# A change to a kernel

A Trainium2 kernel in Tile. Each change is traced through the code before it is run; then its result is given, and at the end why.

## The inputs

From the reference program:

~~~python
D_MODEL = 1024
BATCH = 1
SEQ = 256
DEPTH = 2
CHUNK = 64
N_MIXERS = 2
N_CONV_LAYERS = (DEPTH + 1) // 2
N_RET_LAYERS = DEPTH // 2
CONV_WIDTH = 31
RET_HEADS = 4
RET_QK_DIM = D_MODEL
RET_V_DIM = 2 * D_MODEL
RET_HEAD_QK = RET_QK_DIM // RET_HEADS
RET_HEAD_V = RET_V_DIM // RET_HEADS
ROPE_BASE = 10000.0
N_GROUPS = 4
EXPERTS_PER_GROUP = 8
N_EXPERTS = N_GROUPS * EXPERTS_PER_GROUP
TOP_K_IN_GROUP = 2
EXPERT_FF = D_MODEL // 2
DEEPNORM_ALPHA = (2.0 * DEPTH) ** 0.25
DEEPNORM_BETA = (8.0 * DEPTH) ** -0.25
LN_EPS = 1e-5
kernel_name = "hybrid_conv_retention_hmoe_deepnorm"
_drawn_inputs = setup_inputs
def setup_inputs(seed: int = 0) -> dict:
    key = jax.random.key(seed)
    ks = jax.random.split(key, 26)
    D, F = D_MODEL, EXPERT_FF
    nrm = jax.random.normal
    f32 = jnp.float32
    x = nrm(ks[0], (BATCH, SEQ, D), f32)
    offset = jax.random.randint(ks[1], (BATCH, 1), 0, 4096, dtype=jnp.int32)
    positions = (offset + jnp.arange(SEQ, dtype=jnp.int32)[None, :]).astype(jnp.int32)
    Lc, Lr = N_CONV_LAYERS, N_RET_LAYERS
    return {
        "x": x,
        "positions": positions,
        "conv_w_pw1": nrm(ks[2], (Lc, D, 2 * D), f32) * D ** -0.5,
        "conv_b_pw1": nrm(ks[3], (Lc, 2 * D), f32) * 0.02,
        "conv_w_dw": nrm(ks[4], (Lc, CONV_WIDTH, D), f32) * CONV_WIDTH ** -0.5,
        "conv_b_dw": nrm(ks[5], (Lc, D), f32) * 0.02,
        "conv_ln_g": 1.0 + 0.05 * nrm(ks[6], (Lc, D), f32),
        "conv_ln_b": nrm(ks[7], (Lc, D), f32) * 0.02,
        "conv_w_pw2": nrm(ks[8], (Lc, D, D), f32) * D ** -0.5 * DEEPNORM_BETA,
        "conv_b_pw2": nrm(ks[9], (Lc, D), f32) * 0.02,
        "ret_w_qkvg": nrm(ks[10], (Lr, D, 2 * RET_QK_DIM + 2 * RET_V_DIM), f32) * D ** -0.5,
        "ret_gn_g": 1.0 + 0.05 * nrm(ks[11], (Lr, RET_V_DIM), f32),
        "ret_gn_b": nrm(ks[12], (Lr, RET_V_DIM), f32) * 0.02,
        "ret_w_o": nrm(ks[13], (Lr, RET_V_DIM, D), f32) * RET_V_DIM ** -0.5 * DEEPNORM_BETA,
        "ln1_g": 1.0 + 0.05 * nrm(ks[14], (DEPTH, D), f32),
        "ln1_b": nrm(ks[15], (DEPTH, D), f32) * 0.02,
        "ln2_g": 1.0 + 0.05 * nrm(ks[16], (DEPTH, D), f32),
        "ln2_b": nrm(ks[17], (DEPTH, D), f32) * 0.02,
        "moe_w_grp": nrm(ks[18], (DEPTH, D, N_GROUPS), f32) * D ** -0.5,
        "moe_b_grp": nrm(ks[19], (DEPTH, N_GROUPS), f32) * 0.01,
        "moe_w_route": nrm(ks[20], (DEPTH, D, N_EXPERTS), f32) * D ** -0.5,
        "moe_b_route": nrm(ks[21], (DEPTH, N_EXPERTS), f32) * 0.01,
        "moe_w_gate": nrm(ks[22], (DEPTH, N_EXPERTS, D, F), f32) * D ** -0.5,
        "moe_w_up": nrm(ks[23], (DEPTH, N_EXPERTS, D, F), f32) * D ** -0.5,
        "moe_w_down": nrm(ks[24], (DEPTH, N_EXPERTS, F, D), f32) * F ** -0.5 * DEEPNORM_BETA,
    }
def setup_inputs(seed=0):
    import zlib
    import numpy as np
    out = dict(_drawn_inputs(seed))
    spreads = {}
    factors = {'conv_b_pw1': 5.773,
     'conv_b_dw': 4.317,
     'conv_ln_g': 3.234,
     'conv_ln_b': 6.319,
     'conv_b_pw2': 3.246,
     'ret_gn_g': 4.44,
     'ret_gn_b': 8.0,
     'moe_b_grp': 8.0,
     'moe_b_route': 6.7}
    for name, (base, spread) in spreads.items():
        noise = np.random.default_rng([zlib.crc32(name.encode()), seed]).standard_normal(out[name].shape)
        drawn = base * np.exp(spread * noise) if base else spread * noise
        out[name] = __import__('jax').numpy.asarray(drawn.astype(out[name].dtype))
    for name, factor in factors.items():
        out[name] = (out[name] * factor).astype(out[name].dtype)
    return out
~~~

## The kernel

This version passes the check below. Parts that the changes do not touch are left out, as marked.

~~~python
import math
from collections import deque
from contextlib import ExitStack
import concourse.bass as bass
import concourse.tile as tile
from concourse import mybir
from concourse.masks import make_identity
from concourse._compat import with_exitstack
F32 = mybir.dt.float32
F32R = mybir.dt.float32r
BF = mybir.dt.bfloat16
I32 = mybir.dt.int32
AF = mybir.ActivationFunctionType
OP = mybir.AluOpType
AX = mybir.AxisListType
P = 128
D = 1024
T = 256
KT = 8
DEPTH = 2
NE = 32
FF = 512
CAP = 64
CW = 31
NH = 4
VD = 2048
ALPHA = (2.0 * DEPTH) ** 0.25
EPS = 1e-5
RING = 10
T4 = 9
SPLIT = 4
WARM = [11, 8, 8, 10, 22, 3, 14, 2]
YB = 2
TAPS_PE = [2, 2, 2, 2, 2, 2, 2, 14]
TAPS_POOL = [11, 12, 11, 8, 12, 11, 12, 7]
NCC = 262
GT = 5
DG = 4
GATED_AT = 12
DKN = 384
class Weights:
    def __init__(self, nc, ringp, splitp, pieces):
        self.nc, self.ringp, self.splitp, self.pieces = nc, ringp, splitp, pieces
        self.loaded = 0
        self.tiles, self.parts = {}, {}
        self.order = [2 * i + j for i, (_, sp) in enumerate(pieces) if sp for j in range(2)]
        self.nsplit = 0
        self.nused = 0
        self.at = 0
        self.between = []
        self.stop = len(pieces)
    def load(self, n=1):
        for _ in range(n):
# ... lines 54 to 56 left out
            t = self.ringp.tile([P, 2048], F32, tag="ring", name=f"w{self.loaded}")
# ... lines 58 to 68 left out
    def ahead(self, n, pool=False):
        while self.nsplit - self.nused < n and self.nsplit < len(self.order):
            u = self.order[self.nsplit]
            i, j = divmod(u, 2)
            if i >= min(self.loaded, self.stop):
                return
            w = self.tiles[i][:, 2 * j:2 * j + 2]
            hi = self.splitp.tile([P, 2, 512], F32R, tag="hi", name=f"h{u}")
            lo = self.splitp.tile([P, 2, 512], F32R, tag="lo", name=f"l{u}")
            self.nc.scalar.activation(hi, w, AF.Copy)
            (self.nc.gpsimd if pool else self.nc.vector).tensor_tensor(lo, w, hi.bitcast(F32), op=OP.subtract)
            self.parts[u] = (hi, lo)
            self.nsplit += 1
            if j:
                self.tiles.pop(i)
                self.load()
    def half(self):
        u = self.order[self.nused]
        self.nused += 1
        self.at = u // 2 + 1
        return self.parts.pop(u)
    def take(self):
        i = self.at
        self.at += 1
        return self.tiles.pop(i)
def col_pieces(w, cols, rows, split):
    v = w.rearrange("(k p) f -> p k f", p=P)
    return [(v[:, 4 * r:4 * r + 4, 512 * c:512 * c + 512], split) for c, r in zip(cols, rows)]
@with_exitstack
def trunk(ctx, tc, a, out):
    nc = tc.nc
    ET = mybir.EngineType
    V, S, G, PE = nc.vector, nc.scalar, nc.gpsimd, nc.tensor
    ctx.enter_context(tc.manual_schedule(engines={ET.PE, ET.Activation, ET.DVE, ET.Pool}))
    consts = ctx.enter_context(tc.tile_pool(name="consts", bufs=1))
    ringp = ctx.enter_context(tc.tile_pool(name="ring", bufs=RING))
    splitp = ctx.enter_context(tc.tile_pool(name="split", bufs=SPLIT))
    small = ctx.enter_context(tc.tile_pool(name="small", bufs=2))
    handp = ctx.enter_context(tc.tile_pool(name="hand", bufs=4))
    psum = ctx.enter_context(tc.tile_pool(name="psum", bufs=2, space=bass.MemoryType.PSUM))
    def acc1(name):
        return psum.tile([P, 512], F32, tag="acc", name=name, bufs=4)
    def hand(name, dt):
        return handp.tile([P, 4, T], dt, tag="hd", name=name)
    def sm1(name, dt=F32):
        return psum.tile([P, 512], dt, tag="sm", name=name, bufs=4)
    pieces = []
    pw1 = a["conv_w_pw1"][0].rearrange("(k p) f -> p k f", p=P)
    for c in range(KT):
        pieces.append(([pw1[:, :, g * D + c * P:g * D + c * P + P] for g in (1, 0)], False))
    pieces += col_pieces(a["conv_w_pw2"][0], [0, 1, 0, 1], [0, 0, 1, 1], True)
    def moe_pieces(L):
        wg = a["moe_w_gate"][L].rearrange("e (p k) f -> e p k f", k=KT)
        wu = a["moe_w_up"][L].rearrange("e (p k) f -> e p k f", k=KT)
        wd = a["moe_w_down"][L].rearrange("e (p k) f -> e p k f", k=4)
        o = []
        for e in range(NE):
            for j in range(2):
                o.append((wg[e, :, 4 * j:4 * j + 4, :], True))
                o.append((wu[e, :, 4 * j:4 * j + 4, :], True))
                if 0 < e < NE - 1:
                    o.append((wd[e - 1, :, 2 * j:2 * j + 2, :], False))
        return o + [(wd[e, :, 2 * j:2 * j + 2, :], False) for e in (NE - 2, NE - 1) for j in range(2)]
    pieces += moe_pieces(0)
    ends = [len(pieces)]
    pieces += col_pieces(a["ret_w_qkvg"][0], [c for c in range(12) for _ in range(2)], [0, 1] * 12, True)
    pieces += col_pieces(a["ret_w_o"][0], [0, 1] * 4, [0, 0, 1, 1, 2, 2, 3, 3], True)
    pieces += moe_pieces(1)
    ends.append(len(pieces))
    W = Weights(nc, ringp, splitp, pieces)
    cur = consts.tile([P, 2, D], F32, name="cur")
    cstk = ExitStack()
    cp = cstk.enter_context(tc.tile_pool(name="conv", bufs=1))
    pt = cp.tile([P, KT, 36], F32, name="pt")
    S.dma_start(pt, a["conv_par"])
    xT = cp.tile([P, KT, T], F32, tag="xTt", name="xT")
    def load_x(q):
        nc.sync.dma_start(xT[:, 4 * q:4 * q + 4], a["xT"][:, 4 * q:4 * q + 4])
    load_x(0)
    W.between.append(lambda: load_x(1))
    W.load(3)
    for tt in range(2):
        nc.sync.dma_start(cur[:, tt], a["x"][0, tt * P:(tt + 1) * P, :])
    cc = consts.tile([P, NCC], F32, name="cc")
    nc.sync.dma_start(cc, a["cc"])
    wrt = consts.tile([P, DEPTH, KT, 36], F32, name="wrt")
    nc.sync.dma_start(wrt, a["router_w"])
    brt = consts.tile([1, DEPTH, 36], F32, name="brt")
# ... lines 157 to 159 left out
    slot = cc[:, 257:258]
# ... lines 161 to 163 left out
    onesb = consts.tile([P, P], BF, name="onesb")
    V.memset(onesb, 1.0)
    def warm(n):
        ps = sm1("warm").rearrange("p (a b) -> p a b", a=4)
        for _ in range(n):
            PE.matmul(ps, onesb, onesb[:, None, :].to_broadcast([P, 4, P]), start=True, stop=True)
    warm(WARM[0])
    ident = consts.tile([P, P], F32, name="ident")
    make_identity(nc, ident)
    identb = consts.tile([P, P], BF, name="identb")
    G.tensor_copy(identb, ident)
    onesf = consts.tile([P, P], F32, name="onesf")
    G.memset(onesf, 1.0)
    epsc = consts.tile([P, 1], F32, name="epsc")
    G.memset(epsc, EPS)
    hpi = consts.tile([P, 1], F32, name="hpi")
    G.memset(hpi, math.pi / 2)
    triub = consts.tile([P, P], BF, name="triub")
    cosT = consts.tile([P, T], F32, name="cosT")
    sinT = consts.tile([P, T], F32, name="sinT")
    def row_bcast(src, n):
        return bass.AP(tensor=src.tensor, offset=src.offset, ap=[[0, P], [1, n]])
    def load_ln(pool, which, L, tag="ln"):
        t = pool.tile([P, 2, D], F32, tag=tag, name=f"{which}{L}")
        nc.sync.dma_start(t[:, 0], row_bcast(a[which + "_g"][L], D))
        nc.sync.dma_start(t[:, 1], row_bcast(a[which + "_b"][L], D))
        return t[:, 0], t[:, 1]
    def layer_stats(tt, halves, name):
        st = small.tile([P, 2, 6], F32, tag="bst", name=name + "st")
        for n in range(2):
            V.bn_stats(st[:, n], halves[n])
        mv = small.tile([P, 2], F32, tag="mv", name=name + "mv")
        V.bn_aggr(mv, st)
        std = small.tile([P, 1], F32, tag="std", name=name + "sd")
        S.activation(std, mv[:, 1:2], AF.Sqrt, bias=epsc)
        return mv, std
    def layer_norm(tt, halves, g, b, st):
        mv, std = st
        r = small.tile([P, 1], F32, tag="rst", name=f"r{tt}")
        for n in range(2):
            hs = slice(n * 512, (n + 1) * 512)
            V.scalar_tensor_tensor(cur[:, tt, hs], halves[n], mv[:, 0:1], g[:, hs], op0=OP.subtract, op1=OP.mult)
            if n == 0:
                V.reciprocal(r, std)
        for n in range(2):
            hs = slice(n * 512, (n + 1) * 512)
            V.scalar_tensor_tensor(cur[:, tt, hs], cur[:, tt, hs], r, b[:, hs], op0=OP.mult, op1=OP.add)
    def preload(f):
        t = small.tile([P, 1], F32, tag="pre", name="pre")
        S.activation(t, epsc, f)
    def transposes(tt, evac):
        v = cur[:, tt].rearrange("t (k p) -> t k p", p=P)
        for q in range(2):
            ps = sm1(f"tr{tt}{q}").rearrange("p (a b) -> p a b", a=4)
            for k in range(4):
                PE.transpose(ps[:, k], v[:, q * 4 + k], ident)
            evac(ps, tt, q)
    def rotary_tables(rp):
        if True:
            big = rp.tile([P, 2, D], F32, tag="ln", name="rot")
# ... lines 224 to 232 left out
            def top(v, bits):
                m, ex = math.frexp(v)
                return math.ldexp(math.floor(m * 2.0 ** bits) / 2.0 ** bits, ex)
# ... lines 236 to 242 left out
            def rnd(o, i, m):
                nc.gpsimd.tensor_scalar(o, i, m, None, op0=OP.add)
                nc.gpsimd.tensor_scalar(o, o, m, None, op0=OP.subtract)
            def sub(part, c):
                nc.gpsimd.tensor_scalar(tmp, part, c, None, op0=OP.mult)
                nc.gpsimd.tensor_tensor(ang, ang, tmp, op=OP.subtract)
# ... lines 249 to 265 left out
            def finish():
                nc.scalar.activation(sinT, ang, AF.Sin)
                nc.scalar.activation(tmp, ang, AF.Abs)
                nc.scalar.activation(cosT, tmp, AF.Sin, bias=hpi, scale=-1.0)
            return finish
    mark = {}
    def conv(front):
        bp2 = cp.tile([P, D], F32, name="bp2")
        nc.sync.dma_start(bp2, row_bcast(a["conv_b_pw2"][0], D))
        lg, lb = load_ln(cp, "ln1", 0)
        h = cp.tile([P, KT, T + CW - 1], F32, tag="h", name="h")
        G.memset(h[:, :, 0:CW - 1], 0.0)
        cv = cp.tile([P, KT, T], F32, name="cv")
        shift = cp.tile([P, T], F32, name="shift")
        dgs, sums, gps, ws, sqs, pws = {}, {}, {}, {}, {}, {}
        stat = sm1("stat")
        def taps(c):
            a, b = TAPS_PE[c], TAPS_PE[c] + TAPS_POOL[c]
            return range(a), range(a, b), range(b, CW)
        def tap(c, k):
            return h[:, c, k:k + T], pt[:, c, k:k + 1]
        def diags(c):
            n = TAPS_PE[c]
            dgs[c] = cp.tile([P, n, P], F32, tag=f"dg{n}", bufs=DG if n < 6 else 1, name=f"dg{c}")
            for k in range(n):
                if c < DG or c == KT - 1:
                    V.tensor_scalar(dgs[c][:, k], ident, pt[:, c, k:k + 1], None, op0=OP.mult)
                else:
                    S.activation(dgs[c][:, k], ident, AF.Copy, scale=pt[:, c, k:k + 1])
        def pointwise(c):
            w = W.take()
            ps = sm1(f"pw1_{c}").rearrange("p (a b) -> p a b", a=2)
            for g in range(2):
                for kt in range(KT):
                    PE.matmul(ps[:, 1 - g], w[:, g, kt], xT[:, kt], start=kt == 0, stop=kt == KT - 1)
                    if g == 0 and kt == 5 and c:
                        pe_taps(c - 1)
            W.load()
            pws[c] = ps
        def sigmoid(c):
            sg = cp.tile([P, T], F32, tag="sg", name=f"sg{c}", bufs=2)
            S.activation(sg, pws[c][:, 1], AF.Sigmoid, bias=pt[:, c, 35:36])
            return sg
        def gated(c, sg):
            ps = pws.pop(c)
            V.scalar_tensor_tensor(h[:, c, CW - 1:], ps[:, 0], pt[:, c, 34:35], sg, op0=OP.add, op1=OP.mult)
        def pe_taps(c):
            sums[c] = (acc1(f"dwa{c}"), acc1(f"dwb{c}"))
            n = TAPS_PE[c]
            for k in range(n):
                PE.matmul(sums[c][0][:, :T], dgs[c][:, k], tap(c, k)[0], start=k == 0, stop=k == n - 1,
                          skip_group_check=True)
        def side_taps(c, lo, hi):
            for k in list(taps(c)[1])[lo:hi]:
                src, wk = tap(c, k)
                if c not in gps:
                    gps[c] = cp.tile([P, T], F32, tag="gp", name=f"gp{c}", bufs=2)
                    S.activation(gps[c], src, AF.Identity, bias=pt[:, c, 31:32], scale=wk)
                else:
                    t = cp.tile([P, T], F32, tag="gt", name=f"gt{c}_{k}", bufs=GT)
                    S.activation(t, src, AF.Copy, scale=wk)
                    G.tensor_tensor(gps[c], gps[c], t, op=OP.add)
        def main_taps(c, lo, hi):
            for i, k in list(enumerate(taps(c)[2]))[lo:hi]:
                src, wk = tap(c, k)
                o = sums[c][1 if i < 2 else 1 - i % 2][:, :T]
                if i:
                    V.scalar_tensor_tensor(o, src, wk, o, op0=OP.mult, op1=OP.add)
                elif c > 1:
                    V.scalar_tensor_tensor(o, src, wk, shift, op0=OP.mult, op1=OP.add)
                else:
                    V.tensor_scalar(o, src, wk, None, op0=OP.mult)
        def merge(c, part):
            V.tensor_tensor(cv[:, c], sums[c][1 - part][:, :T], cv[:, c] if part else gps[c], op=OP.add)
        def square(c):
            sqs[c] = cp.tile([P, T], F32, tag="sq", name=f"sq{c}", bufs=2)
            S.activation(sqs[c], cv[:, c], AF.Square)
        def stats(c):
            for tt in range(2):
                for i, src in enumerate((cv[:, c], sqs[c])):
                    at = tt * 2 + i
                    PE.matmul(stat[:, at:at + 1], src[:, tt * P:(tt + 1) * P], onesf[:, 0:1],
                              start=c == 0 and at == 0, stop=c == KT - 1, skip_group_check=True)
        def residual(tt):
            for n in range(2):
                PE.matmul(accs[tt][n], ident, cur[:, tt, n * 512:(n + 1) * 512], start=True, stop=False)
# ... lines 352 to 391 left out
        W.ahead(4, pool=True)
        accs = [[acc1(f"pw2_{tt}{n}") for n in range(2)] for tt in range(2)]
# ... lines 394 to 401 left out
        st = small.tile([P, 2, 2], F32, tag="cst", name="cst")
        V.tensor_scalar(st, stat[:, 0:4].rearrange("p (a b) -> p a b", a=2), 1.0 / D, None, op0=OP.mult)
        var = small.tile([P, 2, 2], F32, tag="cst", name="cvar")
# ... lines 405 to 410 left out
        dg = cp.tile([P, 2, 2, P], F32, name="dgs")
        rows = sm1("rows").rearrange("p (i t) -> p i t", i=2)
        for i in (1, 0):
            for tt in range(2):
                V.tensor_scalar(dg[:, i, tt], ident, st[:, tt, i:i + 1], None, op0=OP.mult)
                PE.matmul(rows[:, i, tt * P:(tt + 1) * P], onesf, dg[:, i, tt], start=True, stop=True)
        mr = cp.tile([P, T], F32, tag="sg", name="mr", bufs=2)
        S.activation(mr, rows[:, 0], AF.Copy)
        residual(1)
        sh = cp.tile([P, KT, T], F32R, tag="xTt", name="sh")
        sl = cp.tile([P, KT, T + CW - 1], F32R, tag="h", name="sl")[:, :, 0:T]
        def split(c):
            S.activation(sh[:, c], cv[:, c], AF.Copy)
            V.tensor_tensor(sl[:, c], cv[:, c], sh[:, c].bitcast(F32), op=OP.subtract)
        def scaled(c):
            V.tensor_tensor(cv[:, c], cv[:, c], rows[:, 1], op=OP.mult)
            (V if c < 2 else G).tensor_tensor(cv[:, c], cv[:, c], mr, op=OP.add)
        for c in range(3):
            scaled(c)
# ... lines 430 to 435 left out
        split(KT - 1)
        project(lambda kt: sh[:, kt], lambda kt: sl[:, kt], 2, accs)
        norms(accs, lg, lb, "lnc", front)
        cstk.close()
    def norms(accs, lg, lb, name, front, ahead=2):
        preload(AF.Sqrt)
        st = [layer_stats(0, accs[0], f"{name}0")]
        W.ahead(ahead, pool=True)
        layer_norm(0, accs[0], lg, lb, st[0])
        front(0)
        st.append(layer_stats(1, accs[1], f"{name}1"))
        layer_norm(1, accs[1], lg, lb, st[1])
        front(1)
    def halves(tt):
        return [cur[:, tt, n * 512:(n + 1) * 512] for n in range(2)]
    def project(sh, sl, nk, accs, before=None, fresh=None):
        def mm(w, kq, j, n, tts, ks):
            hi, lo = w
            for tt in tts:
                ts = slice(tt * P, (tt + 1) * P)
                o = accs[tt][n]
                for k in ks:
                    kt = kq * 4 + j * 2 + k
                    l = kt == nk * 4 - 1
                    PE.matmul(o, sh(kt)[:, ts], hi[:, k], start=tt == fresh and kt == 0, stop=False)
                    PE.matmul(o, sh(kt)[:, ts], lo[:, k], start=False, stop=False)
                    PE.matmul(o, sl(kt)[:, ts], hi[:, k], start=False, stop=l)
        both = range(2)
        for kq in range(nk):
            if before:
                before(kq)
            if kq == 0:
                w = [[W.half() for j in both] for n in both]
                for n in both:
                    mm(w[n][0], kq, 0, n, both, [0])
                mm(w[0][0], kq, 0, 0, both, [1])
                W.ahead(1)
                mm(w[0][1], kq, 1, 0, both, both)
                W.ahead(2)
                mm(w[1][0], kq, 0, 1, both, [1])
                W.ahead(3)
                mm(w[1][1], kq, 1, 1, both, both)
                W.ahead(4)
            elif kq < nk - 1:
                for n in both:
                    for j in both:
                        mm(W.half(), kq, j, n, both, both)
                        W.ahead(4)
            else:
                w = [[W.half() for j in both] for n in both]
                for tt in both:
                    for n in both:
                        for j in both:
                            mm(w[n][j], kq, j, n, [tt], both)
    def ret_front():
        x = [[hand(f"x{p}{q}", F32R) for q in range(2)] for p in "hl"]
        ps0 = {}
        def low(ps, tt, q):
            ts = slice(tt * P, (tt + 1) * P)
            V.tensor_tensor(x[1][q][:, :, ts], ps, x[0][q][:, :, ts].bitcast(F32), op=OP.subtract)
        def evac(ps, tt, q):
            S.activation(x[0][q][:, :, tt * P:(tt + 1) * P], ps, AF.Copy)
            if tt == 0:
                ps0[q] = ps
            else:
                low(ps0[q], 0, q)
                low(ps, tt, q)
        def front(tt):
            transposes(tt, evac)
            warm(WARM[6 + tt])
        mark["x"] = x
        return front
    def retention(front):
        x = mark["x"]
        def xh(kt):
            return x[0][kt // 4][:, kt % 4]
        def xl(kt):
            return x[1][kt // 4][:, kt % 4]
        with tc.tile_pool(name="ret", bufs=1) as rp:
            for tt in range(2):
                G.tensor_scalar(cur[:, tt], cur[:, tt], ALPHA, None, op0=OP.mult)
            def t4(name, dt=F32):
                return rp.tile([P, 2, 512], dt, tag="t4", bufs=T4, name=name)
            qk = [t4(f"qk{h}").rearrange("p a (b t) -> p (a b) t", t=T) for h in range(NH)]
            dms, gns, vv, gg, yh, yl = {}, {}, {}, {}, {}, {}
            def load_head(h):
                dms[h] = rp.tile([P, DKN], F32, tag="dm", name=f"dm{h}", bufs=2)
                nc.sync.dma_start(dms[h], a["decay"][h])
            def load_gn(h):
                gns[h] = rp.tile([P, 2, 512], F32, tag="gn", name=f"gn{h}", bufs=2)
                hs = slice(h * 512, (h + 1) * 512)
                nc.sync.dma_start(gns[h][:, 0], row_bcast(a["ret_gn_g"][0, hs], 512))
                nc.sync.dma_start(gns[h][:, 1], row_bcast(a["ret_gn_b"][0, hs], 512))
            def qk_chunk(c):
# ... lines 530 to 542 left out
                for i in range(2):
                    v, o = ps[i], qk[(c % 2) * 2 + i][:, c // 2 * 2:c // 2 * 2 + 2]
                    t1 = rp.tile([P, 2, T], F32, tag="on", bufs=2, name=f"ro{c}{i}")
# ... lines 546 to 549 left out
            def vg_half(ps, half):
                for j in range(2):
                    hi, lo = W.half()
                    for k in range(2):
                        kt = half * 4 + j * 2 + k
                        for tt in range(2):
                            ts = slice(tt * P, (tt + 1) * P)
                            PE.matmul(ps[tt], xh(kt)[:, ts], hi[:, k], start=kt == 0, stop=False)
                            PE.matmul(ps[tt], xh(kt)[:, ts], lo[:, k], start=False, stop=False)
                            PE.matmul(ps[tt], xl(kt)[:, ts], hi[:, k], start=False, stop=kt == KT - 1)
                    W.ahead(4)
            def scores(h):
                p = rp.tile([P, DKN], F32, tag="pT", name=f"pT{h}", bufs=2)
                ps = sm1(f"sc{h}")
                for jt in range(2):
                    js = slice(jt * P, (jt + 1) * P)
                    o = ps[:, 0:T] if jt == 0 else ps[:, T:T + P]
                    for d2 in range(2):
                        PE.matmul(o, qk[h][:, 2 + d2, js], qk[h][:, d2, jt * P:T], start=d2 == 0, stop=d2 == 1)
                V.tensor_tensor(p, ps[:, :DKN], dms[h], op=OP.mult)
                if h + 2 < NH:
                    load_head(h + 2)
                return p
            def attend(h, p):
                gg[h] = t4(f"gg{h}")
                for it in range(2):
# ... lines 576 to 579 left out
                    st = small.tile([P, 6], F32, tag="ost", name=f"ost{h}{it}")
                    V.bn_stats(st, po)
                    mv = small.tile([P, 2], F32, tag="mv", name=f"omv{h}{it}")
                    V.bn_aggr(mv, st)
                    std = small.tile([P, 1], F32, tag="std", name=f"osd{h}{it}")
# ... lines 585 to 587 left out
                    r = small.tile([P, 1], F32, tag="rst", name=f"or{h}{it}")
# ... lines 589 to 592 left out
            def gate(h, ps):
                for tt in range(2):
                    sg = rp.tile([P, 512], F32, tag="on", bufs=2, name=f"sg{h}{tt}")
                    S.activation(sg, ps[tt], AF.Silu)
                    V.tensor_tensor(gg[h][:, tt], gg[h][:, tt], sg, op=OP.mult)
            def y_tiles(h):
                yh[h], yl[h] = [t4(f"y{p}{h}", F32R).rearrange("p a (b t) -> p (a b) t", t=T) for p in "hl"]
                for tt in range(2):
                    ps = sm1(f"yt{h}{tt}").rearrange("p (a b) -> p a b", a=4)
                    for k in range(4):
                        PE.transpose(ps[:, k], gg[h][:, tt, k * P:(k + 1) * P], ident)
                    ts = slice(tt * P, (tt + 1) * P)
                    S.activation(yh[h][:, :, ts], ps, AF.Copy)
                    V.tensor_tensor(yl[h][:, :, ts], ps, yh[h][:, :, ts].bitcast(F32), op=OP.subtract)
# ... lines 607 to 612 left out
            for c in range(4, 12):
                ps = [acc1(f"vg{c}{tt}") for tt in range(2)]
                vg_half(ps, 0)
                if 0 <= c - 6 < NH:
# ... lines 617 to 622 left out
                if c < 8:
                    vv[c - 4] = t4(f"vv{c - 4}")
                    for tt in range(2):
                        S.activation(vv[c - 4][:, tt], ps[tt], AF.Copy)
                else:
                    gate(c - 8, ps)
            lg, lb = [hand(f"ln1{n}", F32).rearrange("p a t -> p (a t)") for n in "gb"]
            nc.sync.dma_start(lg, row_bcast(a["ln1_g"][1], D))
            nc.sync.dma_start(lb, row_bcast(a["ln1_b"][1], D))
            accs = [[acc1(f"wo_{tt}{n}") for n in range(2)] for tt in range(2)]
            for n in range(2):
                PE.matmul(accs[1][n], ident, cur[:, 1, n * 512:(n + 1) * 512], start=True, stop=False)
            def before(kq):
                if kq in (1, 2):
                    y_tiles(kq + 1)
            project(lambda kt: yh[kt // 4][:, kt % 4], lambda kt: yl[kt // 4][:, kt % 4], NH, accs, before, fresh=0)
            preload(AF.Sqrt)
            rows = halves(0)
            for n in range(2):
                V.tensor_tensor(rows[n], accs[0][n], rows[n], op=OP.add)
            norms([rows, accs[1]], lg, lb, "lnr", front)
    def moe_front(L):
        xT = [hand(f"xr{L}{q}", F32) for q in range(2)]
        lgp = sm1("lg")[:, 0:72].rearrange("p (a b) -> p a b", a=2)
        def evac(ps, tt, q):
            o = xT[q][:, :, tt * P:(tt + 1) * P]
            if tt and q:
                V.tensor_copy(o, ps)
            else:
                S.activation(o, ps, AF.Copy)
        def front(tt):
            PE.matmul(lgp[:, tt], onesf[0:1, :], brt[0:1, L], start=True, stop=False, skip_group_check=True)
            transposes(tt, evac)
            ts = slice(tt * P, (tt + 1) * P)
            for kt in range(KT):
                PE.matmul(lgp[:, tt], xT[kt // 4][:, kt % 4, ts], wrt[:, L, kt], start=False, stop=kt == KT - 1,
                          skip_group_check=True)
            warm(WARM[3 + tt])
        mark["lg"] = lgp
        return front
    def moe(L, next_front):
        lgp = mark["lg"]
        with tc.tile_pool(name=f"moe{L}", bufs=1) as mp:
            x1h = mp.tile([P, 2, KT, P], F32R, name="x1h")
            x1l = mp.tile([P, 2, KT, P], F32R, name="x1l")
            comb = mp.tile([P, 2, NE], F32, name="comb")
            posm = mp.tile([P, 2, NE], F32, name="posm")
            posT = mp.tile([NE, T], BF, name="posT")
            flag = mp.tile([1, 1], I32, name="flag")
            with tc.tile_pool(name=f"exp{L}", bufs=1) as ep, tc.tile_pool(name=f"route{L}", bufs=1) as rp:
                for tt in range(2):
                    v = cur[:, tt].rearrange("t (p k) -> t p k", k=KT)
                    hv = x1h[:, tt].rearrange("t k p -> t p k")
                    lv = x1l[:, tt].rearrange("t k p -> t p k")
                    S.activation(hv, v, AF.Copy)
                    G.tensor_tensor(lv, v, hv.bitcast(F32), op=OP.subtract)
                route(L, rp, lgp, comb, posm, posT, flag)
                fin = experts(L, ep, x1h, x1l, comb, posm, posT, flag, mp)
            lg, lb = mark["ln2"]
            norms(fin, lg, lb, f"lnm{L}", next_front(), 4)
    def route(L, rp, lgp, comb, posm, posT, flag):
        lg = lgp
        def t2(n, name):
            return rp.tile([P, 2, n], F32, name=name) if n > 1 else rp.tile([P, 2], F32, name=name)
        def bc(x, n):
            return x[:, :, None].to_broadcast([P, 2, n])
        def first_max(x, n, name, is_first=OP.is_equal):
            m = t2(1, name + "m")
            V.tensor_reduce(m, x, op=OP.max, axis=AX.X)
            eq = t2(n, name + "e")
            V.tensor_tensor(eq, x, bc(m, n), op=OP.is_equal)
            V.scalar_tensor_tensor(eq, eq, -64.0, iota[:, None, :n].to_broadcast([P, 2, n]), op0=OP.mult, op1=OP.add)
            f = t2(1, name + "f")
            V.tensor_reduce(f, eq, op=OP.min, axis=AX.X)
            V.tensor_tensor(eq, eq, bc(f, n), op=is_first)
            return m, eq
        gm, goh = first_max(lg[:, :, 0:4], 4, "g", OP.not_equal)
        me = t2(32, "me")
        V.scalar_tensor_tensor(me.rearrange("p t (g e) -> p t g e", g=4),
                               goh[:, :, :, None].to_broadcast([P, 2, 4, 8]), -1.0e30,
                               lg[:, :, 4:36].rearrange("p t (g e) -> p t g e", g=4), op0=OP.mult, op1=OP.add)
        gs = t2(4, "gs")
        V.tensor_tensor(gs, lg[:, :, 0:4], bc(gm, 4), op=OP.subtract)
        S.activation(gs, gs, AF.Exp)
        W.ahead(4, pool=True)
        m1, oh1 = first_max(me, 32, "a")
        V.scalar_tensor_tensor(me, oh1, -2.0e30, me, op0=OP.mult, op1=OP.add)
        m2, oh2 = first_max(me, 32, "b")
        mb = rp.tile([P, 2, NE], BF, name="maskb")
        V.tensor_tensor(mb, oh1, oh2, op=OP.add)
        mask = t2(32, "mask")
        V.tensor_tensor(mask, oh1, oh2, op=OP.add)
# ... lines 715 to 718 left out
        V.tensor_tensor(m2, m2, m1, op=OP.subtract)
        ex = t2(1, "ex")
        S.activation(ex, m2, AF.Exp)
        V.scalar_tensor_tensor(posm, pp, 1.0, mask, op0=OP.add, op1=OP.mult)
        def rest():
# ... lines 724 to 732 left out
            posb = rp.tile([P, 2, NE], BF, name="posb")
            V.tensor_copy(posb, posm)
            over = rp.tile([P, 2, NE], BF, name="over")
            V.tensor_scalar(over, posm, CAP + 1.0, None, op0=OP.is_ge)
            def turned():
                pt = sm1("posT", BF)
                for tt in range(2):
                    PE.transpose(pt[:NE, tt * P:(tt + 1) * P], posb[:, tt], identb)
                fp = sm1("flag")
                PE.matmul(fp[:1, 0:64], onesb[:, 0:1], over.rearrange("p a b -> p (a b)"), start=True, stop=True)
                V.tensor_copy(posT, pt[:NE, :T])
                ff = rp.tile([1, 1], F32, name="ff")
                V.tensor_reduce(ff, fp[:1, 0:64], op=OP.add, axis=AX.X)
                V.tensor_copy(flag, ff)
            return turned
        mark["rest"] = rest
    def experts(L, ep, x1h, x1l, comb, posm, posT, flag, mp):
        xg, gsl, hs, s0, ys, ohs, gus, wds = {}, {}, {}, {}, {}, {}, {}, {}
        def one_hots(pr):
            o = ep.tile([P, 2, 2, CAP], F32R, tag="oh", name=f"oh{pr}", bufs=2)
            V.tensor_tensor(o, iota1[:, None, None, :CAP].to_broadcast([P, 2, 2, CAP]),
                            posm[:, :, 2 * pr:2 * pr + 2, None].to_broadcast([P, 2, 2, CAP]), op=OP.is_equal)
            ohs[pr] = o
        def gather(pr):
            o = ohs[pr]
            x = ep.tile([P, KT, 2, 2 * CAP], F32R, tag="xg", name=f"xg{pr}", bufs=2)
            for q in range(4):
                ps = sm1(f"gp{pr}{q}").rearrange("p (k e h c) -> p k e h c", k=2, e=2, h=2)
                for k in range(2):
                    for h, src in enumerate((x1h, x1l)):
                        for tt in range(2):
                            PE.matmul(ps[:, k, :, h], src[:, tt, q * 2 + k], o[:, tt], start=tt == 0, stop=tt == 1)
                S.activation(x[:, q * 2:q * 2 + 2], ps.rearrange("p k e h c -> p k e (h c)"), AF.Copy)
            xg[pr] = x
        def slot_gates(pr):
            e, o = 2 * pr, ohs[pr]
            gp = sm1(f"gs{pr}")
            for j in range(2):
                for tt in range(2):
                    PE.matmul(gp[:CAP, j:j + 1], o[:, tt, j].bitcast(F32), comb[:, tt, e + j:e + j + 1],
                              start=tt == 0, stop=tt == 1)
            g = ep.tile([CAP, 2], F32, tag="gsl", name=f"gsl{pr}", bufs=2)
            V.tensor_copy(g, gp[:CAP, 0:2])
            gsl[pr] = g
        def gate_up(e, i):
            j, m = divmod(i, 2)
            if i == 0:
                gus[e] = [acc1(f"gu{e}{m}") for m in range(2)]
            for b in range(2):
                hi, lo = W.half()
                for k in range(2):
                    kt = j * 4 + b * 2 + k
                    l = xg[e // 2][:, kt, e % 2]
                    PE.matmul(gus[e][m], l, hi[:, k], start=kt == 0, stop=False)
                    PE.matmul(gus[e][m], l, lo[:, k], start=False, stop=kt == KT - 1)
                if i < 3 or b == 0:
                    W.ahead(4)
        def hidden(e):
            ps = gus.pop(e)
            gl = ep.tile([CAP, 2, 512], F32, tag="gl", name=f"gl{e}")
            gu = ep.tile([CAP, 2, 512], F32, tag="gus", name=f"gus{e}")
            for m in range(2):
                S.activation(gl[:, m], ps[m][CAP:P], AF.Copy)
                V.tensor_tensor(gu[:, m], ps[m][0:CAP], gl[:, m], op=OP.add)
            S.activation(gl[:, 0], gu[:, 0], AF.Silu)
            h = ep.tile([CAP, 4, P], F32, tag="h", name=f"h{e}", bufs=2)
            V.scalar_tensor_tensor(h.rearrange("s k p -> s p k"), gl[:, 0].rearrange("s (p k) -> s p k", k=4),
                                   gsl[e // 2][:, e % 2:e % 2 + 1], gu[:, 1].rearrange("s (p k) -> s p k", k=4),
                                   op0=OP.mult, op1=OP.mult)
            hs[e] = h
            W.ahead(4)
        def turn(e):
            h = hs[e]
            p = sm1(f"hT{e}")[:, 0:256].rearrange("p (k c) -> p k c", k=4)
            for k in range(4):
                PE.transpose(p[:, k], h[:, k], ident[:CAP, :CAP])
            hs[e] = ep.tile([P, 4, CAP], F32, tag="h32", name=f"h32{e}", bufs=2)
            S.activation(hs[e], p, AF.Copy)
        def down(e, kt):
            pr, j = e // 2, e % 2
            if j == 0 and kt == 0:
                ys[pr] = [acc1(f"y{pr}{n}") for n in range(2)]
            if kt % 2 == 0:
                wds[e] = W.take()
            for n in range(2):
                PE.matmul(ys[pr][n][j * CAP:(j + 1) * CAP], hs[e][:, kt], wds[e][:, kt % 2, n * 512:(n + 1) * 512],
                          start=kt == 0, stop=kt == 3)
            if kt % 2:
                W.load()
            if kt == 3:
                hs.pop(e)
        def spread(pr):
            sp = sm1(f"sp{pr}")
            for j in range(2):
                e = 2 * pr + j
                PE.matmul(sp[j * CAP:(j + 1) * CAP, :T], identb[:NE, e:e + 1].to_broadcast([NE, CAP]), posT,
                          start=True, stop=True)
            s = ep.tile([P, T], F32R, tag="s0", name=f"s0{pr}", bufs=2)
            V.tensor_scalar(s, sp[:, :T], slot, None, op0=OP.is_equal)
            yh, yl = [hand(f"y{p}{pr}", F32R).rearrange("p a t -> p (a t)").rearrange("p (n c) -> p n c", n=2) for p in "hl"]
            for n in range(2):
                S.activation(yh[:, n], ys[pr][n], AF.Copy)
                V.tensor_tensor(yl[:, n], ys[pr][n], yh[:, n].bitcast(F32), op=OP.subtract)
            s0[pr], ys[pr] = s, (yh, yl)
        def scatter(pr, fin=None):
            for tt in range(2):
                for n in range(2):
                    ps = fin[tt][n] if fin else sm1(f"sc{pr}{tt}{n}")
                    for i in range(2):
                        PE.matmul(ps, s0[pr][:, tt * P:(tt + 1) * P], ys[pr][i][:, n], start=not fin and i == 0,
                                  stop=i == 1)
                    if not fin:
                        o = halves(tt)[n]
                        V.tensor_tensor(o, ps, o, op=OP.add)
        W.stop = ends[L]
        one_hots(0)
        warm(WARM[5])
        gather(0)
        turned = mark["rest"]()
        one_hots(1)
        for e in range(NE):
            last = e == NE - 1
            gate_up(e, 0)
            if e == 0:
# ... lines 857 to 860 left out
            if e >= 2:
                down(e - 2, 3)
                if e % 2:
                    spread((e - 3) // 2)
            if e:
                turn(e - 1)
            gate_up(e, 1)
            if e and not last:
                down(e - 1, 0)
            gate_up(e, 2)
            if e % 2 and e >= 3:
                scatter((e - 3) // 2)
            if e and not last:
                down(e - 1, 1)
            gate_up(e, 3)
            hidden(e)
            if e and not last:
                down(e - 1, 2)
            if e % 2 == 0 and e + 2 < NE:
                pr = e // 2 + 1
                gather(pr)
                slot_gates(pr)
                if 2 * pr + 2 < NE:
                    one_hots(pr + 1)
            if L == 0 and e == 4:
                mark["rot"] = rotary_tables(mp)
            if L == 0 and e == 10:
                mark["rot"]()
            if e == 16:
                mark["ln2"] = load_ln(mp, "ln2", L)
        rv = nc.values_load(flag[0:1, 0:1], min_val=0, max_val=T * NE)
        big = ep.tile([P, 2048], F32, tag="xg", name="ovx", bufs=2)
        mid = [ep.tile([CAP, 1024], F32, tag=t, name="ov" + t) for t in ("gl", "gus")]
        row = ep.tile([P, T], F32, tag="s0", name="ovs", bufs=2)
        with tc.If(rv > 0):
            overflow(L, x1h, x1l, comb, posm, big, mid, row)
        fin = [[sm1(f"fin0{n}") for n in range(2)], [acc1(f"fin1{n}") for n in range(2)]]
        for tt in range(2):
            for n in range(2):
                PE.matmul(fin[tt][n], ident, halves(tt)[n], start=True, stop=False)
        for kt in range(4):
            down(NE - 2, kt)
        turn(NE - 1)
        for kt in range(4):
            down(NE - 1, kt)
        spread(NE // 2 - 1)
        W.stop = len(pieces)
        W.ahead(2, pool=True)
        scatter(NE // 2 - 1, fin)
        preload(AF.Sqrt)
        return fin
    def overflow(L, x1h, x1l, comb, posm, big, mid, row):
        wg = a["moe_w_gate"][L].rearrange("e (p k) f -> e p k f", k=KT)
        wu = a["moe_w_up"][L].rearrange("e (p k) f -> e p k f", k=KT)
        wd = a["moe_w_down"][L].rearrange("e (p k) f -> e p k f", k=4)
        x32 = [x1h.bitcast(F32), x1l.bitcast(F32)]
        with tc.For_i(0, NE) as e:
            es = bass.ds(e, 1)
            pe, ce = big[:, 1920:1922], big[:, 1922:1924]
            nc.vector.tensor_copy(pe, posm[:, :, es].rearrange("p a b -> p (a b)"))
            nc.vector.tensor_copy(ce, comb[:, :, es].rearrange("p a b -> p (a b)"))
            for r in range(1, T // CAP):
                o = big[:, 1536:1664].rearrange("p (a c) -> p a c", a=2)
                nc.vector.tensor_tensor(o, iota1[:, None, r * CAP:(r + 1) * CAP].to_broadcast([P, 2, CAP]),
                                        pe[:, :, None].to_broadcast([P, 2, CAP]), op=OP.is_equal)
                xg = big[:, 0:512].rearrange("p (k c) -> p k c", k=KT)
                ps = sm1(f"og{r}").rearrange("p (k c) -> p k c", k=KT)
                for kt in range(KT):
                    for i in range(4):
                        nc.tensor.matmul(ps[:, kt], x32[i // 2][:, i % 2, kt], o[:, i % 2], start=i == 0, stop=i == 3)
                nc.vector.tensor_copy(xg, ps)
                gp = sm1(f"ogs{r}")
                for tt in range(2):
                    nc.tensor.matmul(gp[:CAP, 0:1], o[:, tt], ce[:, tt:tt + 1], start=tt == 0, stop=tt == 1)
                g = big[:CAP, 1924:1925]
                nc.vector.tensor_copy(g, gp[:CAP, 0:1])
                pt = sm1(f"ot{r}")
                for tt in range(2):
                    nc.tensor.transpose(pt[:CAP, tt * P:(tt + 1) * P], o[:, tt], ident)
                s = row[:CAP]
                nc.vector.tensor_copy(s, pt[:CAP, :T])
                gu = [acc1(f"ogu{r}{m}") for m in range(2)]
                for m, wsrc in enumerate((wg, wu)):
                    for kt in range(KT):
                        w = big[:, 512 + kt % 2 * 512:1024 + kt % 2 * 512]
                        nc.sync.dma_start(w, wsrc[es, :, kt, :].rearrange("o p f -> (o p) f"))
                        nc.tensor.matmul(gu[m][:CAP], xg[:, kt], w, start=kt == 0, stop=kt == KT - 1)
                sg = mid[0][:, 0:512]
                nc.scalar.activation(sg, gu[0][:CAP], AF.Silu)
                h = mid[0][:, 512:1024].rearrange("s (k p) -> s k p", k=4)
                nc.vector.scalar_tensor_tensor(h.rearrange("s k p -> s p k"), sg.rearrange("s (p k) -> s p k", k=4), g,
                                               gu[1][:CAP].rearrange("s (p k) -> s p k", k=4),
                                               op0=OP.mult, op1=OP.mult)
                pt = sm1(f"oh{r}")[:, 0:256].rearrange("p (k c) -> p k c", k=4)
                for k in range(4):
                    nc.tensor.transpose(pt[:, k], h[:, k], ident[:CAP, :CAP])
                ht = big[:, 1664:1920].rearrange("p (k c) -> p k c", k=4)
                nc.vector.tensor_copy(ht, pt)
                y = [acc1(f"oy{r}{n}") for n in range(2)]
                for n in range(2):
                    for kt in range(4):
                        w = big[:, 512 + kt % 2 * 512:1024 + kt % 2 * 512]
                        nc.sync.dma_start(w, wd[es, :, kt, n * 512:(n + 1) * 512].rearrange("o p f -> (o p) f"))
                        nc.tensor.matmul(y[n][:CAP], ht[:, kt], w, start=kt == 0, stop=kt == 3)
                ysb = mid[1].rearrange("s (n c) -> s n c", n=2)
                for n in range(2):
                    nc.vector.tensor_copy(ysb[:, n], y[n][:CAP])
                for tt in range(2):
                    for n in range(2):
                        ps = sm1(f"os{r}{tt}{n}")
                        nc.tensor.matmul(ps, s[:, tt * P:(tt + 1) * P], ysb[:, n], start=True, stop=True)
                        c = cur[:, tt, n * 512:(n + 1) * 512]
                        nc.vector.tensor_tensor(c, ps, c, op=OP.add)
    def out_front():
        def front(tt):
            for n in range(2):
                nc.sync.dma_start(out[0, tt * P:(tt + 1) * P, n * 512:(n + 1) * 512], halves(tt)[n])
        return front
    conv(moe_front(0))
    moe(0, ret_front)
# ... lines 981 to 1011 left out
_INS = ["x", "positions", "conv_w_pw1", "conv_w_pw2", "conv_b_pw2", "ret_w_qkvg", "ret_gn_g", "ret_gn_b", "ret_w_o",
        "ln1_g", "ln1_b", "ln2_g", "ln2_b", "moe_w_gate", "moe_w_up", "moe_w_down"]
def kernel(**inputs):
# ... lines 1015 to 1019 left out
    for n, v in _layout(inputs).items():
# ... lines 1021 to 1023 left out
        aps[n] = nc.dram_tensor(f"in_{n}_dram", v.shape, mybir.dt.from_np(v.dtype), kind="ExternalInput").ap()
    out = nc.dram_tensor("out_0_dram", (1, T, D), F32, kind="ExternalOutput").ap()
# ... lines 1026 to 1030 left out
~~~

## The check

Each version is built for the chip and then run in the instruction-level simulator with its race detector on. The run must end, and the outputs must be finite and agree with the reference within bounds. A version can fail by a data race, a semaphore race, a deadlock, NaN or inf, wrong values, a read of memory that it has not written, or a refusal by the build. The simulator fills memory that was never written with NaN and refuses most reads of bytes that still belong to an earlier tile. Tile gives a tile its slot at its first write; tiles of one tag take their slots in the order in which the code first writes them, while other ready work may be reordered; a deadlock over slots is found when the kernel is built.

## Change 1, to the kernel above

~~~diff
--- before.py
+++ after.py
@@ -126,9 +126,9 @@
             for j in range(2):
                 o.append((wg[e, :, 4 * j:4 * j + 4, :], True))
                 o.append((wu[e, :, 4 * j:4 * j + 4, :], True))
-                if 0 < e < NE - 1:
+                if e:
                     o.append((wd[e - 1, :, 2 * j:2 * j + 2, :], False))
-        return o + [(wd[e, :, 2 * j:2 * j + 2, :], False) for e in (NE - 2, NE - 1) for j in range(2)]
+        return o + [(wd[NE - 1, :, 2 * j:2 * j + 2, :], False) for j in range(2)]
     pieces += moe_pieces(0)
     ends = [len(pieces)]
     pieces += col_pieces(a["ret_w_qkvg"][0], [c for c in range(12) for _ in range(2)], [0, 1] * 12, True)
@@ -437,12 +437,14 @@
         project(lambda kt: sh[:, kt], lambda kt: sl[:, kt], 2, accs)
         norms(accs, lg, lb, "lnc", front)
         cstk.close()
-    def norms(accs, lg, lb, name, front, ahead=2):
+    def norms(accs, lg, lb, name, front, ahead=2, late=()):
         preload(AF.Sqrt)
         st = [layer_stats(0, accs[0], f"{name}0")]
         W.ahead(ahead, pool=True)
         layer_norm(0, accs[0], lg, lb, st[0])
         front(0)
+        for f in late:
+            f()
         st.append(layer_stats(1, accs[1], f"{name}1"))
         layer_norm(1, accs[1], lg, lb, st[1])
         front(1)
@@ -636,7 +638,6 @@
                 if kq in (1, 2):
                     y_tiles(kq + 1)
             project(lambda kt: yh[kt // 4][:, kt % 4], lambda kt: yl[kt // 4][:, kt % 4], NH, accs, before, fresh=0)
-            preload(AF.Sqrt)
             rows = halves(0)
             for n in range(2):
                 V.tensor_tensor(rows[n], accs[0][n], rows[n], op=OP.add)
@@ -679,7 +680,7 @@
                 route(L, rp, lgp, comb, posm, posT, flag)
                 fin = experts(L, ep, x1h, x1l, comb, posm, posT, flag, mp)
             lg, lb = mark["ln2"]
-            norms(fin, lg, lb, f"lnm{L}", next_front(), 4)
+            norms([fin, halves(1)], lg, lb, f"lnm{L}", next_front(), 4, mark["late"])
     def route(L, rp, lgp, comb, posm, posT, flag):
         lg = lgp
         def t2(n, name):
@@ -834,16 +835,21 @@
                 S.activation(yh[:, n], ys[pr][n], AF.Copy)
                 V.tensor_tensor(yl[:, n], ys[pr][n], yh[:, n].bitcast(F32), op=OP.subtract)
             s0[pr], ys[pr] = s, (yh, yl)
-        def scatter(pr, fin=None):
+        def scatter(pr, fin=None, last=False):
             for tt in range(2):
                 for n in range(2):
-                    ps = fin[tt][n] if fin else sm1(f"sc{pr}{tt}{n}")
+                    on = fin and tt == 0
+                    ps = fin[n] if on else sm1(f"sc{pr}{tt}{n}")
                     for i in range(2):
-                        PE.matmul(ps, s0[pr][:, tt * P:(tt + 1) * P], ys[pr][i][:, n], start=not fin and i == 0,
-                                  stop=i == 1)
-                    if not fin:
-                        o = halves(tt)[n]
+                        PE.matmul(ps, s0[pr][:, tt * P:(tt + 1) * P], ys[pr][i][:, n], start=not on and i == 0,
+                                  stop=i == 1 and (last or not on))
+                    o = halves(tt)[n]
+                    if last and tt:
+                        late.append(lambda o=o, ps=ps: V.tensor_tensor(o, ps, o, op=OP.add))
+                    elif not on:
                         V.tensor_tensor(o, ps, o, op=OP.add)
+        late = []
+        mark["late"] = late
         W.stop = ends[L]
         one_hots(0)
         warm(WARM[5])
@@ -865,16 +871,27 @@
             if e:
                 turn(e - 1)
             gate_up(e, 1)
-            if e and not last:
+            if last:
+                rv = nc.values_load(flag[0:1, 0:1], min_val=0, max_val=T * NE)
+                big = ep.tile([P, 2048], F32, tag="xg", name="ovx", bufs=2)
+                mid = [ep.tile([CAP, 1024], F32, tag=t, name="ov" + t) for t in ("gl", "gus")]
+                row = ep.tile([P, T], F32, tag="s0", name="ovs", bufs=2)
+                with tc.If(rv > 0):
+                    overflow(L, x1h, x1l, comb, posm, big, mid, row)
+                fin = [sm1(f"fin{n}") for n in range(2)]
+                for n in range(2):
+                    PE.matmul(fin[n], ident, halves(0)[n], start=True, stop=False)
+                scatter((e - 3) // 2, fin)
+            if e:
                 down(e - 1, 0)
             gate_up(e, 2)
-            if e % 2 and e >= 3:
+            if e % 2 and e >= 3 and not last:
                 scatter((e - 3) // 2)
-            if e and not last:
+            if e:
                 down(e - 1, 1)
             gate_up(e, 3)
             hidden(e)
-            if e and not last:
+            if e:
                 down(e - 1, 2)
             if e % 2 == 0 and e + 2 < NE:
                 pr = e // 2 + 1
@@ -888,26 +905,13 @@
                 mark["rot"]()
             if e == 16:
                 mark["ln2"] = load_ln(mp, "ln2", L)
-        rv = nc.values_load(flag[0:1, 0:1], min_val=0, max_val=T * NE)
-        big = ep.tile([P, 2048], F32, tag="xg", name="ovx", bufs=2)
-        mid = [ep.tile([CAP, 1024], F32, tag=t, name="ov" + t) for t in ("gl", "gus")]
-        row = ep.tile([P, T], F32, tag="s0", name="ovs", bufs=2)
-        with tc.If(rv > 0):
-            overflow(L, x1h, x1l, comb, posm, big, mid, row)
-        fin = [[sm1(f"fin0{n}") for n in range(2)], [acc1(f"fin1{n}") for n in range(2)]]
-        for tt in range(2):
-            for n in range(2):
-                PE.matmul(fin[tt][n], ident, halves(tt)[n], start=True, stop=False)
-        for kt in range(4):
-            down(NE - 2, kt)
+        down(NE - 2, 3)
         turn(NE - 1)
         for kt in range(4):
             down(NE - 1, kt)
         spread(NE // 2 - 1)
+        scatter(NE // 2 - 1, fin, True)
         W.stop = len(pieces)
-        W.ahead(2, pool=True)
-        scatter(NE // 2 - 1, fin)
-        preload(AF.Sqrt)
         return fin
     def overflow(L, x1h, x1l, comb, posm, big, mid, row):
         wg = a["moe_w_gate"][L].rearrange("e (p k) f -> e p k f", k=KT)
~~~

### Trace

1. Hunks in order.
- `moe_pieces`: `wd[30]` moves inside e=31's pieces; only `wd[31]` stays at the tail.
- `norms`: new `late`, called after `front(0)`.
- `retention`: one `preload(AF.Sqrt)` goes.
- `moe`: passes `[fin, halves(1)]` and `mark["late"]`.
- `scatter`: `fin` now covers tt=0 only (two `sm` banks). tt=1 uses fresh `sm` tiles added into `cur`, deferred when `last`.
- Expert loop: `values_load`, `If`/`overflow`, `fin` and scatter(14) move to e=31 after `gate_up(31, 1)`. Touched tags: `xg`, `gl`, `gus`, `s0`, `sm`, `acc`. down(30, 0..2) joins the loop.
- Tail: down(30, 3), turn(31), down(31, *), spread(15), scatter(15, fin, True); one `W.ahead(2)` and one preload go.

2. Does the weight order match consumption? For e=1, pieces run wg j0, wu j0, wd[0] j0, wg j1, wu j1, wd[0] j1. `gate_up(1, 1)` ends with `self.at = u // 2 + 1`, the index of wd[0] j0, which down(0, 0) takes. `gate_up(1, 3)` leaves `at` at wd[0] j1 for down(0, 2). e=16 repeats this. At e=31, down(30, 0) and down(30, 2) take wd[30] j0 and j1; then down(31, 0) and down(31, 2) take the last two. The wd count was 60+4=64 and is 62+2=64, so `ends` holds. Every `take` pair still reaches `W.load()` at odd kt. The body of `load` is partly left out, but the number of calls to it does not change here.

3. Are the splits present when `half()` pops them? `gate_up(31, *)` runs between `W.ahead(4)` calls as in a middle trip. `W.stop` is lifted before `norms`, whose `W.ahead(4, pool=True)` makes four halves. That covers the removed `W.ahead(2)`, because no `half()` lies between. At L=1 the order list is exhausted and the while condition ends it.

4. `acc` has 4 banks. At the moved overflow, gus[31] holds two and spread(14) has read ys[14], leaving two. `ogu` takes both; Silu and the hidden product read them before `oy` is written, so `oy` can follow. Could strict rotation force `oy` onto gus[31]? At e=3 the original writes gus[3] while y0 is live and gus[2] has just been freed. Strict rotation would block PE there before down(1, 3), so the printed passing order needs a free slot rather than the next one. After overflow, gus[31] plus ys[15] make exactly 4, because `fin` no longer uses `acc`.

5. SBUF tags at overflow. `xg` has 2 slots: xg[15] is still needed by gate_up(31, 2), and xg[14] ended at e=29, so `ovx` has a slot. Both shapes are 8192 bytes per partition. `gl` and `gus` have one slot each; hidden(30) is finished and gl31/gus31 are first written in hidden(31), after overflow's last access. `s0` has 2: s0[14] must survive for scatter(14), s0[13] ended in scatter(13) at e=29, so `ovs` takes that slot and s0[15] can use it later. `hd` has 4: y14's pair and y15's pair fit.

6. Is the overflow sum still right? It adds into `cur` before `fin[n]` is seeded from `halves(0)`, so tt=0 carries it. For tt=1, scatter(14) and scatter(15) add afterwards. `posm`, `comb`, `x1h` and `x1l` live in `mp`, still open, and nothing in the moved block rewrites them. The flag is produced by `turned`, whose call site is in the left-out e==0 lines; the hunk does not touch them.

7. PSUM flags on `fin[n]`: identity has `start=True, stop=False`; scatter(14) has start False and stop False for both i; scatter(15) closes with `last`. The Trainium skill's PSUM page says `first_mm` clears a whole 2 KiB bank on the written quadrants. Each [P,512] fp32 tile is one bank, so starts in sc, hT31 or sp15 cannot clear the bits of `fin`. For tt=1, `on` is False, giving start at i=0 and stop at i=1. With `fin=None`, `not on` is True, as before.
In ys[15], e=30 writes quadrants 0 and 1 and e=31 writes 2 and 3, so their starts are separate.

8. `sm` has 4 banks. Two are `fin`; sc14 at tt=1, hT31 and sp15 pass through the other two, each with its reader already in code. scatter(15) then leaves sc15_10 and sc15_11 live until `late`, so all four are held entering `norms`.
`layer_norm(0)` reads `fin` in its first two VectorE operations, freeing two for tr00 and tr01. At L=0 `ret_front` keeps those through `ps0[q] = ps`. Then `warm(WARM[6])` needs a fifth bank before `for f in late` appears in the code. Does this cycle?

9. PE stands at warm until an sc15 bank is released. The release needs `V.tensor_tensor(o, ps, o, op=OP.add)`. VectorE's earlier work is the stats and layer_norm(0), whose inputs are `fin` and the ScalarE Sqrt. The tt=0 evac is `S.activation` alone, and `low` waits for tt=1. Sqrt precedes the evacs on ScalarE. The splits in `W.ahead` use ScalarE and GpSimd with weights already loaded. Thus the late adds depend only on scatter(15), already ahead of warm on PE; the bank frees and warm proceeds. front(1) then holds tr00, tr01, tr10, tr11: four, with warm released. No cycle closes.

10. Does `layer_stats(1, halves(1))` see the late sums? `V.bn_stats` reads the same `cur` bytes the late adds wrote, a tracked read after write. The DVE page warns that queue order alone does not make this safe; Tile supplies the semaphore, and none of this is inside a critical block. The lambda binds `o=o, ps=ps`, so both halves are distinct. `cur` in place as `halves` and output is element aligned, and each late add has one PSUM input. `psum` outlives `ep`, so pool closure does not take the sc15 banks.

11. Removed preloads: `norms` still begins with `preload(AF.Sqrt)`, and no reader used the removed tiles. `mark["late"]` is set in `experts` before `moe` evaluates it; `late` exists before the first scatter.
The `If` now sits among live tiles (gus[31], four splits, xg[15]), but nothing ahead of it in code consumes a result from behind it.

12. Forecast: no fault is established. The riskiest new access is the warm bank in `front(0)` against the deferred sc15 banks; the late VectorE add, independent of that warm, closes it. Some risk remains in the dynamic block placed mid-expert. A pass is expected.

Verdict before the run: it passes the check (chance of passing: 80 in 100).

### Result

The version deadlocked.

~~~text
DeadlockException: Deadlock detected!
Tile ogu10_5848 (needed by I-5790, BassTileConditionalBlock from kernel.py::879) is waiting for a slot of tag 'acc' of pool 'psum' (bufs=4); only 2 of that tag's slots are held (by gu310_5712, gu311_5713), but this control-flow block can't start until as many are free as its body uses.
Tile w210_6186 (needed by I-6187, InstDMACopy from kernel.py::66) is waiting for a slot of tag 'ring' of pool 'ring' (bufs=10); all of that tag's slots are held by w198_5559, w201_5628, w202_5632, w203_5657, w204_5677, w205_5681, w206_5708, w207_5730, w208_5734, w209_5770.
If the tiles on a line above must be live at the same time, raise bufs= for their tag or give some of them another tag.
  line 1030, in kernel: with tile.TileContext(nc) as tc:
~~~

## Trying a fix

The first line names a block-entry demand: the body that uses `ogu10` cannot start while `gu310` and `gu311` hold two of the four `acc` slots. `overflow` writes an `ogu` pair and an `oy` pair, and the block must find all the slots its body uses free at entry; reuse inside, as step 4 assumed, does not lower that. The change moved the `If` between `gate_up(31, 1)` and `hidden(31)`, which alone frees the held pair. The `ring` line follows: w198, for `down(30, 0)`, waits on PE behind the block. With the body as it is, the repair needs a point with `acc` empty: finish `down(29, 3)` and `spread(14)`, enter the block, then call `gate_up(31, 0)`. This keeps the early `fin` and scatter(14), unlike returning the block to the tail.

~~~diff
--- before.py
+++ after.py
@@ -859,4 +859,13 @@
         for e in range(NE):
             last = e == NE - 1
+            if last:
+                down(e - 2, 3)
+                spread((e - 3) // 2)
+                rv = nc.values_load(flag[0:1, 0:1], min_val=0, max_val=T * NE)
+                big = ep.tile([P, 2048], F32, tag="xg", name="ovx", bufs=2)
+                mid = [ep.tile([CAP, 1024], F32, tag=t, name="ov" + t) for t in ("gl", "gus")]
+                row = ep.tile([P, T], F32, tag="s0", name="ovs", bufs=2)
+                with tc.If(rv > 0):
+                    overflow(L, x1h, x1l, comb, posm, big, mid, row)
             gate_up(e, 0)
             if e == 0:
@@ -865,5 +874,5 @@
                 for tt in range(2):
                     G.tensor_scalar(cur[:, tt], cur[:, tt], ALPHA, None, op0=OP.mult)
-            if e >= 2:
+            if e >= 2 and not last:
                 down(e - 2, 3)
                 if e % 2:
@@ -873,10 +882,4 @@
             gate_up(e, 1)
             if last:
-                rv = nc.values_load(flag[0:1, 0:1], min_val=0, max_val=T * NE)
-                big = ep.tile([P, 2048], F32, tag="xg", name="ovx", bufs=2)
-                mid = [ep.tile([CAP, 1024], F32, tag=t, name="ov" + t) for t in ("gl", "gus")]
-                row = ep.tile([P, T], F32, tag="s0", name="ovs", bufs=2)
-                with tc.If(rv > 0):
-                    overflow(L, x1h, x1l, comb, posm, big, mid, row)
                 fin = [sm1(f"fin{n}") for n in range(2)]
                 for n in range(2):
~~~

At the new entry `hidden(30)` has read gus[30] and `spread(14)` has read ys[14], so all four `acc` slots can be free. `xg`, `s0`, `gl` and `gus` keep the slots the body needs, and `sm` drains. `down(29, 3)` takes no new piece, so weight order holds. The remaining risk is a second fault hidden by the first, chiefly the late sums at the fifth `sm` bank. A pass is expected. Chance of passing: 81 in 100.

The patched version passed the check.

The pass confirms that the earlier entry point meets the slot demand; it does not show whether `overflow` ran, and the patched version was not run on a chip. The message proves a demand above two, not its exact figure. The patch removes the fault and keeps the early `fin` and scatter(14). It gives up having `gate_up(31, 0)`, `turn(30)` and `gate_up(31, 1)` in front of the block. No hunk was tested alone.

## Why change 1 failed

The rule that decides is the message's: a control-flow block starts only when as many slots of a tag are free as its body uses for tiles first written inside it, so its demand falls due as a whole at entry. A holder that the body does not use, released only by work kept behind the block, therefore closes a cycle when the slots it leaves are fewer than the body uses. Before the change the block stood after the loop: `hidden(31)` and `spread(14)` were in front of it, and ys[15] was first written behind it.

On a chip. The build stops while the instructions are being ordered, so no program exists and nothing reaches a chip.

The trace in hindsight. Step 4 went wrong: "`ogu` takes both; Silu and the hidden product read them before `oy` is written, so `oy` can follow." It let the body take slots one by one, as if its instructions could be scheduled singly. The block is scheduled as one unit. The printed code was enough to raise the doubt: each round writes two `ogu` and two `oy` tiles against `bufs=4`, while `gus[31]` still had to be read behind the block.

Step 11's "nothing ahead of it in code consumes a result from behind it" holds for data but leaves out slots. Step 12 named a "dynamic block placed mid-expert" as a remaining risk, yet took the `warm` bank in `front(0)` for the riskiest place. That bank use is unchanged in the patched version, which passed. Step 8 is wrong in a detail that decides nothing: `V.reciprocal(r, std)` stands between the two reads of `fin` in `layer_norm(0)`, so they are its first and third VectorE operations, not its first two. The piece count of 64 in step 2 and the tag counts in step 5 hold.

To carry over. When a conditional block moves among live tiles, count for each pool tag the slots its body uses as a demand due at entry, and check that at least that many slots remain when every tile that the body does not use and whose last use comes behind the block keeps its own. A tile may stay live across the block where the tag has slots to spare, as xg[15] does in the patched version.
